# A change to a kernel

A Trainium2 kernel in raw Bass. Each change is traced through the code before it is run; then its result is given, and at the end why.

## The inputs

From the reference program:

~~~python
D_MODEL = 1024
BATCH = 1
SEQ = 1024
DEPTH = 2
DEC_BATCH = 8
DEC_SEQ = 1
PAST_LEN = 4096
PAGE_SIZE = 128
N_AB = (DEPTH + 1) // 2
N_C = DEPTH // 2
SB_HEADS = 8
SB_HEAD_DIM = 64
SB_WIDTH = SB_HEADS * SB_HEAD_DIM
SB_BLOCK = 128
SB_LOGIT_BIAS_INIT = -8.0
GDN_HEADS = 4
GDN_DK = 128
GDN_DV = 128
GDN_WIDTH = GDN_HEADS * GDN_DV
GDN_CONV_DIM = GDN_HEADS * (2 * GDN_DK + GDN_DV)
CONV_W = 4
GDN_CHUNK = 64
AB_SIZES = (SB_WIDTH, SB_WIDTH, SB_WIDTH, SB_WIDTH, GDN_CONV_DIM, GDN_WIDTH, GDN_HEADS, GDN_HEADS)
AB_IN = 4 * SB_WIDTH + GDN_CONV_DIM + GDN_WIDTH + 2 * GDN_HEADS
AB_OUT = SB_WIDTH + GDN_WIDTH
RET_HEADS = 4
RET_DK = D_MODEL // RET_HEADS
RET_DV = 2 * D_MODEL // RET_HEADS
RET_WIDTH = RET_HEADS * RET_DV
RET_CHUNK = 128
ROPE_BASE = 10000.0
C_SIZES = (RET_HEADS * RET_DK, RET_HEADS * RET_DK, RET_WIDTH, RET_WIDTH)
C_IN = 2 * RET_HEADS * RET_DK + 2 * RET_WIDTH
MEM_LEN = 256
XA_HEADS = 4
XA_HEAD_DIM = D_MODEL // XA_HEADS
NORM_EPS = 1e-6
~~~

The reference program's inputs, by name, type and shape:

~~~text
x_prompt: float32 [1, 1024, 1024]
x_sample: float32 [8, 1, 1024]
mem_prompt: float32 [1, 256, 1024]
cache_sb_k: float32 [1, 320, 128, 8, 64]
cache_sb_v: float32 [1, 320, 128, 8, 64]
state_gdn: float32 [1, 8, 4, 128, 128]
state_gdn_conv: float32 [1, 8, 3, 1536]
state_ret: float32 [1, 8, 4, 256, 512]
cache_mem_k: float32 [2, 8, 256, 4, 256]
cache_mem_v: float32 [2, 8, 256, 4, 256]
page_table: int32 [8, 32]
norm_mix_g: float32 [2, 1024]
norm_xa_g: float32 [2, 1024]
w_in_ab: float32 [1, 1024, 4104]
sb_logit_bias: float32 [1, 8]
conv_w_gdn: float32 [1, 4, 1536]
gdn_a_log: float32 [1, 4]
gdn_dt_bias: float32 [1, 4]
gdn_norm_g: float32 [1, 128]
w_out_ab: float32 [1, 1024, 1024]
w_in_c: float32 [1, 1024, 6144]
ret_norm_g: float32 [1, 512]
w_out_c: float32 [1, 2048, 1024]
xa_wq: float32 [2, 1024, 1024]
xa_wk: float32 [2, 1024, 1024]
xa_wv: float32 [2, 1024, 1024]
xa_wo: float32 [2, 1024, 1024]
norm_final_g: float32 [1024]
~~~

## The kernel

This version passes the check below. Parts that the changes do not touch are left out, as marked.

~~~python
import concourse.bass as bass
import numpy as np
from concourse import mybir
from contextlib import ExitStack
from dataclasses import dataclass
D = 1024
T = 1024
S = 8
NT = T + S
MEM = 256
PAST_PAGES = 32
PAGE = 128
# ... lines 13 to 17 left out
KT = D // 128
NCH = 3
# ... lines 20 to 29 left out
C_Q, C_K, C_V, C_PLAIN, C_Z, C_TILES = 0, 8, 16, 32, 32, 48
# ... lines 31 to 56 left out
    on = (p // 32 == p % 32 // 8) & (np.arange(512)[None, :] // 64 == p % 8)
# ... lines 58 to 84 left out
class Kit:
# ... lines 86 to 95 left out
        for kt in range(KT):
            sp.dma_start(self.y[:, kt, :], src[tile0 + kt, :, 0:CH]).then_inc(self.y_in[kt], 16)
    def early_cross(self, xq, kv, kv0, mem_k, s0, layer):
        def then(sp, t, mm_done, done, stored):
# ... lines 100 to 113 left out
        return then
# ... lines 115 to 143 left out
def pair_views(k, hi, lo):
    t1 = (hi[:, 0:4, CH:2 * CH], lo[:, 0:4, CH:2 * CH])
# ... lines 146 to 152 left out
def linear(k, w, w0, n_tiles, hi, lo, funcs, out, next_weights, beside):
# ... lines 154 to 157 left out
    with ExitStack() as ctx:
        def sem(name):
            return k.semaphore(k.name(name))
# ... lines 161 to 163 left out
        t1, t2, t4 = pair_views(k, hi, lo)
        t3 = (t3_words[:, 0], t3_words[:, 1])
        b11, b21, b22 = ((m[0], m[1]) for m in ((hi[:, 0:4, 0:CH], lo[:, 0:4, 0:CH]), (hi[:, 4:8, 0:CH], lo[:, 4:8, 0:CH]),
                                                (hi[:, 4:8, CH:2 * CH], lo[:, 4:8, CH:2 * CH])))
# ... lines 168 to 180 left out
        whole = {HALF_A11: r11, HALF_A12: r12, HALF_A22: r22, HALF_S2: f2, HALF_S1: f1, HALF_S3: f3, HALF_A21: r21,
                 HALF_S4: f4}
# ... lines 183 to 200 left out
        assert funcs[0][1] is AF.Copy and funcs[1][1] is AF.Silu
# ... lines 202 to 205 left out
        def _(sp):
# ... lines 207 to 216 left out
            for i in range(P):
# ... lines 218 to 222 left out
                else:
                    sp.wait_ge(lo_done, nth[i, HALF_A21])
                    sp.wait_ge(s_done, 4 * (i + 1))
                    k.early_weights(sp, next_weights)
# ... lines 227 to 370 left out
        def _(pe):
            def product(o, ws, xs, first, final, more=False):
                for t in range(4):
                    a, b = 128 * t, 128 * t + 128
                    pe.matmul(o, ws[0][:, a:b], xs[0][:, t, :], start=first and t == 0, stop=False, skip_group_check=more)
                    pe.matmul(o, ws[0][:, a:b], xs[1][:, t, :], start=False, stop=False, skip_group_check=more)
                    last = pe.matmul(o, ws[1][:, a:b], xs[0][:, t, :], start=False, stop=final and t == 3,
                                     skip_group_check=more)
                return last
            std_top = (hi[:, 0:4, 2 * CH:NT], lo[:, 0:4, 2 * CH:NT])
            std_bottom = (hi[:, 4:8, 2 * CH:NT], lo[:, 4:8, 2 * CH:NT])
# ... lines 382 to 392 left out
                if i:
                    pe.wait_ge(out21, i)
                else:
                    pe.wait_ge(t4_lo, 1)
                product(D_, a22, t4, True, True).then_inc(mm_done, 1)
                pe.wait_ge(copy_done, i + 1)
                product(A, a12, b21, False, True, more=True).then_inc(mm_done, 1)
                pe.wait_ge(lo_done, nth[i, HALF_S2])
                if i:
                    pe.wait_ge(u3_done, i)
                product(B, s2, t2, True, True).then_inc(mm_done, 1)
                pe.wait_ge(lo_done, nth[i, HALF_S1])
                if i:
                    pe.wait_ge(out12, i)
                product(E, s1_s4, t1, True, True).then_inc(mm_done, 1)
                pe.wait_ge(lo_done, nth[i, HALF_S3])
                pe.wait_ge(u2_done, i + 1)
                if i == 0:
                    pe.wait_ge(t3_lo, 1)
                product(B, s3, t3, False, True, more=True).then_inc(mm_done, 1)
                pe.wait_ge(lo_done, nth[i, HALF_A21])
                if i:
                    pe.wait_ge(out_std1, i)
                product(F1, a21, std_top, True, False)
                product(F1, a22, std_bottom, False, True).then_inc(mm_done, 1)
                pe.wait_ge(lo_done, nth[i, HALF_S4])
                pe.wait_ge(out22, i + 1)
                product(E, s1_s4, b22, False, True, more=True).then_inc(mm_done, 1)
        for u in range(2):
            k.raw_n[u] += n_tiles // 2
@dataclass
class Pass:
    w: object
    w0: int
# ... lines 427 to 433 stand in the diff
    RAW = 2
    PASS = NCH * KT
    N = PASS * len(passes)
    LOADS = [p for p in passes if p.load]
    R = len(LOADS)
    RES = PASS * R
    SQ0 = RES - PASS
    NORMED = final is not None or R < len(passes)
    RATE = 2 if final else 1
    END = N + (KT if final else 3)
    gain, g_col = (final[0:2] if final else passes[-1].norm or (None, 0))
    with ExitStack() as ctx:
        def sb(name, shape, dt=f32):
            return ctx.enter_context(nc.sbuf_tensor(k.name(name), shape, dt))
        def sem(name):
            return k.semaphore(k.name(name))
        raw, loaded, w_seen = k.raw, k.raw_in, list(k.raw_n)
        y, y_in, y_seen = k.y, k.y_in, list(k.y_n)
        w_hi, w_lo = (k.w_halves[:, KT * KT * 128 * j:KT * KT * 128 * (j + 1)].rearrange("p (t n) -> p t n", t=KT)
                      for j in range(2))
        sq = sb("sq", [128, 2, CH])
        scaled_x = sb("scaled", [128, 4, CH])
# ... lines 456 to 461 stand in the diff
             "w_hi_done", "w_lo_done", "mm_done", "x_hi_done", "x_lo_done", "resid_done", "sq_done", "add_done", "sum_done",
             "log_done", "r_done", "scaled_done", "n_hi_done", "n_lo_done", "out_done", "first_high", "first_low"))
        def cols(c):
            return slice(CH * c, CH * c + CH)
        def chunk_of(n):
            return n // KT % NCH
        def acc(n):
            return ps[:, n % BANKS, 0:CH]
        def sum_at(n):
            c = (n - SQ0) // KT - 1
            return c if NORMED and 0 <= c < NCH and (n - SQ0) % KT == (3 if n < N else 2) else None
        def norm_at(n):
            found = []
            for c in range(NCH):
                first = SQ0 + KT * (c + 1) + (4 if SQ0 + KT * (c + 1) < N else 3)
                if NORMED and first <= n < first + KT // RATE:
                    found += [(c, RATE * (n - first) + j) for j in range(RATE)]
            return found
        def weight_at(n):
            found = [m for m in (n + 2,) if 2 <= m < KT]
            for p in range(1, len(passes)):
                t = n - 1 - (PASS * p - KT)
                if 0 <= t < KT:
                    found.append(KT * p + t)
            return found
# ... lines 487 to 492 stand in the diff
            return scaled_x[:, kt % 4, :] if spill is None else k.x[:, kt, cols(c)]
        FIRST_TILE = (slice(0, 2 * 128), slice(2 * 128, KT * 128))
        def split_low(eng, m):
            eng.wait_ge(hi_done, m)
            return eng.tensor_tensor(w_lo[:, m % KT, :], raw[:, m % RAW, :], w_hi[:, m % KT, :].bitcast(f32), ALU.subtract)
        block = ctx.enter_context(nc.Block())
        @block.sync
        def _(sp):
            def weights(m):
                if m >= RAW:
                    sp.wait_ge(*low(m - RAW))
                p = passes[m // KT]
                sp.dma_start(raw[:, m % RAW, :], p.w[p.w0 + m % KT]).then_inc(loaded[m % RAW], 16)
            def inputs(q, kt):
                if q >= 1:
                    sp.wait_ge(x_lo_done, KT * (q - 1) + kt + 1)
                src, tile0 = LOADS[q // NCH].load
                sp.dma_start(y[:, kt, :], src[tile0 + kt, :, cols(q % NCH)]).then_inc(y_in[kt], 16)
            def store(n):
                j = n - RES
                sp.wait_ge(out_done, j + 1)
                p = passes[n // PASS]
                sp.dma_start(p.out[n % KT, :, cols(chunk_of(n))], y[:, j % 4, :]).then_inc(stored[j % 4], 16)
            def store_final(c, kt):
                sp.wait_ge(scaled_done, KT * c + kt + 1)
                sp.dma_start(final[2][kt - 1:kt + 1, :, cols(c)].rearrange("t p n -> p t n"),
                             scaled_x[:, (kt - 1) % 4:(kt - 1) % 4 + 2, :]).then_inc(stored[kt // 2 % 2], 16)
            if not ready:
                for kt in range(KT):
                    inputs(0, kt)
            for n in range(END):
                at = load_at(n)
                if at:
# ... lines 526 to 531 stand in the diff
                    m = n - 2
                    sp.wait_ge(resid_done, m + 1)
                    sp.dma_start(spill[m % KT, :, cols(chunk_of(m))], k.x[:, m % KT, cols(chunk_of(m))]
                                 ).then_inc(spilled[chunk_of(m)], 16)
                if next_weights and n == N - KT + 2:
                    sp.wait_ge(*low(KT * len(passes) - 1))
                    k.early_weights(sp, next_weights)
                if then and N - KT < n <= N:
                    then(sp, n - 1 - (N - KT), mm_done, n, stored)
                if final:
                    for c, kt in norm_at(n):
                        if kt % 2:
                            store_final(c, kt)
            if final:
                for u in range(2):
                    sp.wait_ge(stored[u], 16 * NCH * KT // 4)
            elif R < len(passes):
                for u in range(4):
                    sp.wait_ge(stored[u], 16 * (N - RES) // 4)
        @block.scalar
        def _(act):
            def high(m):
                act.wait_ge(loaded[m % RAW], 16 * (w_seen[m % RAW] + m // RAW + 1))
                if m >= KT:
                    act.wait_ge(mm_done, PASS * (m // KT) - KT + m % KT + 1)
                act.copy(w_hi[:, m % KT, :], raw[:, m % RAW, :]).then_inc(hi_done, 1)
            def input_high(q, kt):
                act.wait_ge(y_in[kt], 16 * (y_seen[kt] + q + 1))
                if q >= NCH:
                    act.wait_ge(mm_done, KT * (q - NCH) + KT)
                act.copy(hi[:, kt, cols(q % NCH)], y[:, kt, :]).then_inc(x_hi_done, 1)
            def square(n):
                j, t = n - SQ0, n % KT
                add = (KT - 1) * (j // KT) + t - 1
                act.wait_ge(resid_done, n + 1)
                if t and add >= 2:
                    act.wait_ge(add_done, add - 1)
                act.activation(sq[:, add % 2, :] if t else k.sumsq[:, cols(chunk_of(n))], k.x[:, t, cols(chunk_of(n))],
# ... lines 570 to 578 left out
            def normed_high(c, kt):
                act.wait_ge(scaled_done, KT * c + kt + 1)
                act.copy(hi[:, kt, cols(c)], normed(c, kt)).then_inc(n_hi_done, 1)
            def term_high(j, free):
                act.wait_ge(pre_done, free)
                act.wait_ge(mm_done, N - KT)
                act.copy(pair_views(k, hi, lo)[j][0], quarter(k, j, j)).then_inc(t_hi_done, 1)
# ... lines 586 to 594 left out
                input_high(0, part)
            input_high(0, 2)
            high(1)
            for kt in range(3, KT):
                input_high(0, kt)
            act.preload_act_table_set("natural_log_exp_and_others")
            for n in range(END):
                if sum_at(n) is not None:
                    inverse_root(sum_at(n))
                if RES < n <= N:
                    evacuate(n - 1)
                at = load_at(n)
                if at:
                    input_high(*at)
                for m in weight_at(n):
                    high(m)
                if SQ0 < n <= RES:
                    square(n - 1)
                if not final:
                    for c, kt in norm_at(n):
                        normed_high(c, kt)
                if spill is not None and n == N - 7:
                    term_high(1, 3)
                    term_high(0, 1)
        @block.gpsimd
        def _(pool):
            for m in range(1, KT * len(passes)):
                split_low(pool, m).then_inc(lo_done, 1)
        @block.vector
        def _(dve):
            def input_low(q, kt):
                dve.wait_ge(x_hi_done, KT * q + kt + 1)
                c = q % NCH
                dve.tensor_tensor(lo[:, kt, cols(c)], y[:, kt, :], hi[:, kt, cols(c)].bitcast(f32),
# ... lines 629 to 634 stand in the diff
                j, t = n - SQ0, n % KT
                add = (KT - 1) * (j // KT) + t - 1
                dve.wait_ge(sq_done, j + 1)
                if add:
                    dve.wait_ge(add_done, add)
                s = k.sumsq[:, cols(chunk_of(n))]
                dve.tensor_tensor(s, s, sq[:, add % 2, :], ALU.add).then_inc(add_done, 1)
            def scaled(c, kt):
                done = KT * c + kt
                dve.wait_ge(r_done, c + 1)
                if spill is not None:
                    dve.wait_ge(spilled[c], 16 * KT)
                if done >= 4 and final:
                    dve.wait_ge(stored[kt // 2 % 2], 16 * (done // 4))
                if done >= 4 and not final and spill is None:
                    dve.wait_ge(n_lo_done, done - 3)
                dve.scalar_tensor_tensor(normed(c, kt), k.x[:, kt, cols(c)], gain[:, g_col + kt:g_col + kt + 1],
                                         rstd[:, c % 2, :], ALU.mult, ALU.mult).then_inc(scaled_done, 1)
            def normed_low(c, kt):
                dve.wait_ge(n_hi_done, KT * c + kt + 1)
                dve.tensor_tensor(lo[:, kt, cols(c)], normed(c, kt), hi[:, kt, cols(c)].bitcast(f32),
                                  ALU.subtract).then_inc(n_lo_done, 1)
            def term(j):
                dst = ((0, 0), (0, 1), (1, 1), (1, 0))[j]
                a, b = (((0, 1), (0, 0)), ((1, 1), (0, 1)), ((1, 1), (0, 0)), ((1, 1), (1, 0)))[j]
                if j:
                    dve.wait_ge(pre_done, j)
                else:
                    dve.wait_ge(n_lo_done, 2 * KT)
                dve.tensor_tensor(quarter(k, *dst), quarter(k, *a), quarter(k, *b), ALU.subtract).then_inc(pre_done, 1)
            def term_low(j, n):
                dve.wait_ge(t_hi_done, n)
                view = pair_views(k, hi, lo)[j]
                dve.tensor_tensor(view[1], quarter(k, j, j), view[0].bitcast(f32), ALU.subtract).then_inc(t_lo_done, 1)
# ... lines 669 to 675 left out
            for n in range(END):
# ... lines 677 to 683 left out
                if not final:
# ... lines 685 to 688 left out
                if spill is not None and N - 11 <= n < N - 7:
                    term(n - (N - 11))
            if spill is not None:
# ... lines 692 to 694 left out
        def _(pe):
# ... lines 696 to 701 left out
            def product(n, kt):
                t, c, a, b = n % KT, chunk_of(n), kt * 128, kt * 128 + 128
                h, l = hi[:, kt, cols(c)], lo[:, kt, cols(c)]
# ... lines 705 to 718 left out
            for n in range(2, END):
                if sum_at(n) is not None:
# ... lines 721 to 723 left out
                if n % PASS < KT:
                    pe.wait_ge(*low(KT * (n // PASS) + n % KT))
# ... lines 726 to 733 left out
        for u in range(RAW):
            k.raw_n[u] += KT * len(passes) // RAW
        for kt in range(KT):
# ... lines 737 to 744 left out
def sb_prompt(k, ab, og, cache_k, cache_v, keep):
# ... lines 746 to 773 left out
    with ExitStack() as ctx:
        def sb(name, shape, dt=f32):
            return ctx.enter_context(nc.sbuf_tensor(k.name(name), shape, dt))
        def sem(name):
            return k.semaphore(k.name(name))
# ... lines 779 to 797 left out
        acc_done, sum_done, a_done, av_done, og_done, stored, zeroed = (
            sem(x) for x in ("acc", "sum", "a", "av", "og", "stored", "zeroed"))
# ... lines 800 to 806 left out
        def _(sp):
# ... lines 808 to 813 left out
            def store(p):
                sp.wait_ge(og_done, 2 * p + 2)
                sp.dma_start(og[p][:, 0:T], gated[:, :]).then_inc(stored, 16)
# ... lines 817 to 846 left out
            sp.dma_start(og[0:4, :, T:NT].rearrange("t p n -> p t n"), s_gated[:, :, :]).then_inc(s_stored, 16)
# ... lines 848 to 1148 left out
def head(k, x_t, mem_t, tables, w_ab, w_mem, gains, g_col, hi, lo, ab, mem_kv, keep):
# ... lines 1150 to 1156 left out
    with ExitStack() as ctx:
        def sb(name, shape, dt=f32):
            return ctx.enter_context(nc.sbuf_tensor(k.name(name), shape, dt))
        def sem(name):
            return k.semaphore(k.name(name))
# ... lines 1162 to 1214 left out
        def _(act):
# ... lines 1216 to 1239 left out
            for n in range(N):
# ... lines 1241 to 1246 left out
                if NORM_AT <= n < NORM_AT + KT:
                    kt = n - NORM_AT
                    act.wait_ge(y_done, kt + 1)
                    act.copy(hi[:, kt, :], x[:, kt, :]).then_inc(x_hi_done, 1)
                evacuate(n)
        @block.vector
        def _(dve):
# ... lines 1254 to 1257 left out
            def scaled(kt):
                dve.scalar_tensor_tensor(x[:, kt, :], x[:, kt, :], gains[:, g_col + kt:g_col + kt + 1], rstd[:, :],
                                         ALU.mult, ALU.mult).then_inc(y_done, 1)
            def low_input(kt):
                dve.wait_ge(x_hi_done, kt + 1)
                dve.tensor_tensor(lo[:, kt, :], x[:, kt, :], hi[:, kt, :].bitcast(f32),
# ... lines 1264 to 1287 left out
        def _(pe):
            pe.wait_ge(mem_lo_done, 1)
            for n in range(N):
                kind, t = HEAD_ORDER[n]
                pe.wait_ge(lo_done, n + 1)
                if same_bank(n) is not None:
# ... lines 1294 to 1297 left out
                mov, chunks, width = ((m_hi, m_lo), 1, MEM) if kind == "mem" else ((hi, lo), NCH, CH)
# ... lines 1299 to 1323 left out
def sample_buffers(k, ctx):
    nc, f32 = k.nc, k.f32
    def sb(name, shape, dt=f32):
        return ctx.enter_context(nc.sbuf_tensor(k.name(name), shape, dt))
# ... lines 1328 to 1339 left out
def weave(k, w_ab, hi, lo, ab, cache_k, cache_v, page_table, bias, keep):
# ... lines 1341 to 1350 left out
    with ExitStack() as ctx:
        def sb(name, shape, dt=f32):
            return ctx.enter_context(nc.sbuf_tensor(k.name(name), shape, dt))
        def sem(name):
            return k.semaphore(k.name(name))
# ... lines 1356 to 1565 left out
        def _(pe):
# ... lines 1567 to 1583 left out
            def chunk(n, c):
# ... lines 1585 to 1589 left out
                for kt in range(KT):
                    x, y = kt * 128, kt * 128 + 128
                    h, l = hi[:, kt, c * CH:c * CH + CH], lo[:, kt, c * CH:c * CH + CH]
# ... lines 1593 to 1635 left out
def gdn_front(k, ab, conv, conv_w, conv_buf, conv_s, a_log, dt_bias, beta, cols, gs, gc_rows):
# ... lines 1637 to 1640 left out
    with ExitStack() as ctx:
        def sb(name, shape):
            return ctx.enter_context(nc.sbuf_tensor(k.name(name), shape, f32))
        def sem(name):
            return k.semaphore(k.name(name))
# ... lines 1646 to 1655 left out
        w_in, small_in, zeroed, diag_done, chain, conv_done, pe_conv_done, chain_s, tail_done = (
            sem(n) for n in ("w_in", "small_in", "zeroed", "diag", "chain", "conv", "pe_conv", "chain_s", "tail"))
# ... lines 1658 to 1680 left out
        order = [m for pair in zip(range(NQK // GROUP), range(NQK // GROUP, N // GROUP)) for m in pair]
# ... lines 1682 to 1769 left out
        def _(dve):
# ... lines 1771 to 1827 left out
            for t in range(NQK):
# ... lines 1829 to 1832 left out
                dve.tensor_scalar(a, x[:, t, 0:T], w[:, t, 0:1], None, ALU.mult).then_inc(chain, 1)
                for j in range(1, TAPS):
                    dve.wait_ge(chain, (TAPS - 1) * t + j)
                    dve.scalar_tensor_tensor(a, x[:, t, j:j + T], w[:, t, j:j + 1], a, ALU.mult,
                                             ALU.add).then_inc(chain if j < TAPS - 1 else conv_done, 1)
# ... lines 1838 to 1898 left out
def gdn(k, ab, conv, conv_ends, og, gains, a_log, dt_bias, state_in, state_p, state_s, copies, next_weights):
    nc, ALU, AF, f32, ps = k.nc, k.ALU, k.AF, k.f32, k.ps
    NG = NCK * GH
    with ExitStack() as ctx:
        def sb(name, shape):
            return ctx.enter_context(nc.sbuf_tensor(k.name(name), shape, f32))
        beta = sb("beta", [128, NCK + 1, GH])
        cols = sb("cols", [128, 4, NG])
        gs = sb("gs", [128, 2, GH * S])
        with nc.sbuf_tensor(k.name("gc_rows"), [128, NG, 128], f32) as gc_rows:
            gdn_front(k, ab, conv, *conv_ends, a_log, dt_bias, beta, cols, gs, gc_rows)
            gdn_delta(k, conv, og, gains, ab, beta, cols, gs, gc_rows, state_in, state_p, state_s, copies, next_weights)
def gdn_delta(k, conv, og, gains, ab, beta, cols, gs, gc_rows, state_in, state_p, state_s, copies, next_weights):
# ... lines 1912 to 1917 left out
    with ExitStack() as ctx:
        def sb(name, shape):
            return ctx.enter_context(nc.sbuf_tensor(k.name(name), shape, f32))
        def sem(name):
            return k.semaphore(k.name(name))
# ... lines 1923 to 1933 left out
            sem(n) for n in ("kt", "vt", "kbed", "kd", "vbd", "w", "u", "wc", "uc", "er", "qe"))
# ... lines 1935 to 1996 left out
        def _(sp):
            def load(dst, j, i, landed):
# ... lines 1999 to 2003 left out
            def load_states(h):
                sp.dma_start(st[:, h], state_in[:, h].rearrange("s p n -> p s n")).then_inc(st_in[h], 16)
            def store_out(c):
                sp.wait_ge(out_done, c + 1)
                sp.dma_start(og[GH:2 * GH, :, CHUNK * c:CHUNK * c + width(c)].rearrange("t p n -> p t n"),
# ... lines 2009 to 2011 left out
            def store_states(h):
                sp.wait_ge(st_done, 2 * h + 2)
                sp.dma_start(state_s[:, h].rearrange("s p n -> p s n"), st[:, h]).then_inc(st_stored, 16)
            load(kk, 1, 0, loaded)
            load(q, 0, 0, loaded)
            load(v, 2, 0, v_in)
# ... lines 2018 to 2024 left out
            k.early_weights(sp, next_weights)
            for h in range(2, GH):
                load_states(h)
            for i in range(NI):
                a = 2 * i - 2
                if i + 1 < NI:
                    sp.wait_ge(kt_done, i + 1)
                    sp.wait_ge(qk_done, i + 1)
                    load(kk, 1, i + 1, loaded)
                    sp.wait_ge(qe_done, i + 1)
                    load(q, 0, i + 1, loaded)
# ... lines 2036 to 2042 left out
                if i + 1 < NI:
                    sp.wait_ge(vt_done, i + 1)
                    load(v, 2, i + 1, v_in)
# ... lines 2046 to 2050 left out
            sp.dma_start(state_p, s[:, NCK % 2]).then_inc(p_stored, 16)
# ... lines 2052 to 2059 left out
        def _(dve):
# ... lines 2061 to 2099 left out
            def normed(c):
# ... lines 2101 to 2109 left out
                dve.scalar_tensor_tensor(out[:, c % 2, :, 0:w], y[:, :, 0:w], gains[:, G_GDN:G_GDN + 1],
# ... lines 2111 to 2468 left out
def cross_attend(k, xq, kv, kv0, mem_k, mem_v, s0, og, layer):
# ... lines 2470 to 2483 left out
    with ExitStack() as ctx:
        def sb(name, shape):
            return ctx.enter_context(nc.sbuf_tensor(k.name(name), shape, f32))
        def sem(name):
            return k.semaphore(k.name(name))
# ... lines 2489 to 2516 left out
        def _(sp):
# ... lines 2518 to 2532 left out
            def store(n):
                sp.wait_ge(oc_done, n + 1)
                sp.dma_start(og[2 * (n // PER):2 * (n // PER) + 2, :, BT * (n % PER):BT * (n % PER) + BT]
# ... lines 2536 to 2549 left out
            k.early_inputs(sp, og, 0)
            store(NBATCH - 1)
            sp.wait_ge(so_done, 1)
            sp.dma_start(og[0:KT, :, T:NT].rearrange("t p n -> p t n"), so[:, :, :]).then_inc(so_stored, 16)
# ... lines 2554 to 2755 left out
            act.copy(so[:, :, :].rearrange("p f s -> p (f s)"), ps[:, 7, 0:KT * S]).then_inc(so_done, 1)
def rotary_tiles(k):
    rope, x, *qk = (k.w_words[:, 2 * NT * j:2 * NT * (j + 1)].rearrange("p (t n) -> p t n", t=2) for j in range(6))
    return rope, x, k.w_words[:, 12 * NT:13 * NT].rearrange("p (t n) -> p t n", t=2), qk
def rotate_part(k, pool, i, n, cs, x, t, dst, parts, rotated):
    ALU = k.ALU
    half, z = i // 2 % 2, slice(NT // 2 * (i % 2), NT // 2 * (i % 2 + 1))
    a, b, op = ((0, 1, ALU.subtract), (1, 0, ALU.add))[half]
    if n:
        pool.wait_ge(rotated, n)
    pool.tensor_tensor(t[:, 0], x[:, a, z], cs[:, 0, z], ALU.mult).then_inc(parts, 1)
    pool.tensor_tensor(t[:, 1], x[:, b, z], cs[:, 1, z], ALU.mult).then_inc(parts, 1)
    pool.wait_ge(parts, 2 * n + 2)
    pool.tensor_tensor(dst[:, half, z], t[:, 0], t[:, 1], op).then_inc(rotated, 1)
def first_rotation(k, pool, stored, cc, rope, tiles):
    cs, x, t, qk = tiles
    table, x_in, parts, rotated = (k.semaphore(k.name(n)) for n in ("table", "rot_in", "rot_products", "rotated"))
    def load(j):
        pool.dma_start(x[:, :, :], cc[(C_Q, C_K)[j]:(C_Q, C_K)[j] + 2].rearrange("t p n -> p t n")).then_inc(x_in, 16)
    def part(n):
        if n % 4 == 0:
            pool.wait_ge(x_in, 16 * (n // 4 + 1))
        rotate_part(k, pool, n % 4, n, cs, x, t, qk[n // 4], parts, rotated)
    def later(i):
        if i == 1:
            pool.wait_ge(table, 16)
        if 1 <= i <= 8:
            part(i - 1)
        if i == 4:
            for st in stored:
                pool.wait_ge(st, 16)
            pool.wait_ge(rotated, 4)
            load(1)
    pool.dma_start(cs[:, :, :], rope).then_inc(table, 16)
# ... lines 2790 to 2796 stand in the diff
    DV = 4
    NV, NG, NSL = 3, 3, 2
    assert NCK == S
    cs, x, t, qk = tiles
    items = []
    for g in range(1, G + 1):
        items.append((g, ("o", g - 1)))
        if g % NCK == 2 and g > NCK:
            items.append((g, ("s", g // NCK - 1)))
    items.append((G + 1, ("s", RH - 1)))
    index = {item: i for i, (_, item) in enumerate(items)}
    def items_at(g):
        return [item for at, item in items if at == g]
    def items_until(g):
        return sum(at <= g for at, _ in items)
    with ExitStack() as ctx:
        def sb(name, shape, dt=f32):
            return ctx.enter_context(nc.sbuf_tensor(k.name(name), shape, dt))
        def sem(name):
            return k.semaphore(k.name(name))
        def word(a, n):
            return k.w_words[:, 13 * NT + a:13 * NT + a + n]
        kz, qx = (word(512 * j, 512).rearrange("p (u t n) -> p u t n", u=2, t=2) for j in range(2))
        inner = word(1024, 256).rearrange("p (u n) -> p u n", u=2)
        so = word(1280, 1024).rearrange("p (s n) -> p s n", s=S)
        sq2, sq1 = (word(2304 + 256 * j, 256).rearrange("p (u n) -> p u n", u=2) for j in range(2))
        so_all = word(2816, DV * S).rearrange("p (s d) -> p d s", d=DV)
        rc = sb("ret_c", [128, RH, RETC_W])
        vt = sb("ret_vt", [128, NV, DV, 128])
        v = sb("ret_v", [128, 2, 512])
        s = sb("ret_s", [128, 2, 2, 512])
        gate, gate_s = sb("ret_gate", [128, NG, DV, 128]), sb("ret_gate_s", [128, RH, DV, S])
        sq, gr, out = (sb(n, [128, 2, DV, 128]) for n in ("ret_sq", "ret_gr", "ret_out"))
        r = sb("ret_r", [128, 2, 128])
        vs, ks = sb("rs_v", [128, RH, DV, S]), sb("rs_k", [128, 2, 2, S])
        sel = sb("rs_sel", [128, 2, S, 128], k.f32r)
        v_hi, v_lo = sb("rs_v_hi", [128, 512], k.f32r), sb("rs_v_lo", [128, 512], k.f32r)
        qz = sb("rs_q_blocks", [128, 2, 2, S, 32])
        old = sb("rs_old", [128, NSL, 2, 512])
        new = sb("rs_new", [128, 2, 2, 512])
        c_in, vs_in, gate_s_in, p_stored = sem("c_in"), sem("vs_in"), sem("gate_s_in"), sem("p_stored")
        v_in, gate_in, old_in = ([sem(f"{n}{u}") for u in range(m)] for n, m in (("v_in", NV), ("gate_in", NG), ("old", NSL)))
        out_stored, new_stored = ([sem(f"{n}{u}") for u in range(2)] for n in ("out_st", "new_st"))
        i_done, in_done, kt_done, kz_done, vt_done, v_done, qx_done, o_done, ds_done, s_done = (
            sem(n) for n in ("i", "inner", "kt", "kz", "vt", "v", "qx", "o", "ds", "s"))
        sq_done, sq2_done, sq1_done, ss_done, log_done, r_done, gr_done, out_done = (
            sem(n) for n in ("sq", "sq2", "sq1", "ss", "log", "r", "gr", "out"))
        rows_done, scaled, new_done, so_done, so_rows_done, all_done, all_copied = (
            sem(n) for n in ("rows", "scaled", "new", "so", "so_rows", "so_all", "so_copied"))
# ... lines 2846 to 2852 stand in the diff
        def k_of(h):
            return qk[2 * (h % 2) + 1]
        def at(g):
            return g // NCK, g % NCK, slice(CHUNK * (g % NCK), CHUNK * (g % NCK) + CHUNK)
        def width(item):
            return CHUNK if item[0] == "o" else S
        def source(item):
            return ps[:, 3 + item[1] % 2, :].rearrange("p (d n) -> p d n", d=DV) if item[0] == "o" else so_all
        block = ctx.enter_context(nc.Block())
        @block.sync
        def _(sp):
            def values(g):
                h, c, cols = at(g)
                if g >= NV:
                    sp.wait_ge(vt_done, g - NV + 1)
                sp.dma_start(vt[:, g % NV], cc[C_V + 4 * h:C_V + 4 * h + 4, :, cols].rearrange("t p n -> p t n")
                             ).then_inc(v_in[g % NV], 16)
            def gates(g):
                h, c, cols = at(g)
                if g >= NG:
                    sp.wait_ge(gr_done, index["o", g - NG] + 1)
                sp.dma_start(gate[:, g % NG], cc[C_Z + 4 * h:C_Z + 4 * h + 4, :, cols].rearrange("t p n -> p t n")
                             ).then_inc(gate_in[g % NG], 16)
            def state(g):
                h, c, cols = at(g)
                if g >= NSL:
                    sp.wait_ge(scaled, g - NSL + 1)
                sp.dma_start(old[:, g % NSL], state_in[c, h].rearrange("t p n -> p t n")).then_inc(old_in[g % NSL], 16)
            def store_state(g):
                h, c, cols = at(g)
                sp.wait_ge(new_done, 2 * g + 2)
                sp.dma_start(state_s[c, h].rearrange("t p n -> p t n"), new[:, g % 2]).then_inc(new_stored[g % 2], 16)
            def store_out(item):
                i = index[item]
                h, a = (item[1] // NCK, CHUNK * (item[1] % NCK)) if item[0] == "o" else (item[1], T)
                sp.wait_ge(out_done, i + 1)
                sp.dma_start(og[4 * h:4 * h + 4, :, a:a + width(item)].rearrange("t p n -> p t n"),
                             out[:, i % 2, :, 0:width(item)]).then_inc(out_stored[i % 2], 16)
            values(0)
            sp.dma_start(vs[:, :, :, :], cc[C_V:C_V + 4 * RH, :, T:NT].rearrange("(h t) p n -> p h t n", h=RH)).then_inc(vs_in, 16)
            sp.dma_start(rc[:, :, :], ret_const.rearrange("h p n -> p h n")).then_inc(c_in, 16)
            state(0)
            values(1)
            gates(0)
            state(1)
            gates(1)
            values(2)
            sp.dma_start(gate_s[:, :, :, :], cc[C_Z:C_Z + 4 * RH, :, T:NT].rearrange("(h t) p n -> p h t n", h=RH)
                         ).then_inc(gate_s_in, 16)
            for g in range(G):
                if g + NV < G:
                    values(g + NV)
                if g + NSL < G:
# ... lines 2906 to 2913 stand in the diff
                    k.early_inputs(sp, og, 0)
                store_state(g)
                for item in items_at(g):
                    store_out(item)
                if g % NCK == NCK - 1:
                    sp.wait_ge(s_done, 2 * g + 2)
                    sp.dma_start(state_p[g // NCK].rearrange("t p n -> p t n"), s[:, (g + 1) % 2]).then_inc(p_stored, 16)
# ... lines 2921 to 2927 stand in the diff
        @block.tensor
        def _(pe):
            def sample_values():
                pe.wait_ge(vs_in, 16)
                for h in range(RH):
                    for d in range(DV):
                        last = pe.matmul(ps[32 * h:32 * h + S, 7, 128 * d:128 * d + 128], vs[:, h, d, :], k.c("ident"), start=True,
                                         stop=True)
                last.then_inc(vr_done, 1)
            def rows(g):
                h, c, cols = at(g)
                if g == 0:
                    pe.wait_ge(vr_hi_done, RH)
                    pe.wait_ge(vr_lo_done, RH)
                if c == 0:
                    pe.wait_ge(sel_done, h + 1)
                if g >= 1:
                    pe.wait_ge(new_done, 2 * g)
                pe.matmul(ps[:, 7, :], sel[:, h % 2, c, :], v_hi[:, :], start=True, stop=False)
                pe.matmul(ps[:, 7, :], sel[:, h % 2, c, :], v_lo[:, :], start=False, stop=True).then_inc(rows_done, 1)
            def sample_out(g):
                h, c, cols = at(g)
                pe.wait_ge(new_done, 2 * g + 2)
                pe.wait_ge(in_done, min(g + 3, G))
                if g >= 1:
                    pe.wait_ge(so_rows_done, g)
                if c == 0:
                    pe.wait_ge(qz_done, h + 1)
                for d in range(DV):
                    for j in range(2):
                        last = pe.matmul(ps[32 * d:32 * d + 32, 0, SO:SO + 128], qz[:, h % 2, j, c, :],
                                         new[:, g % 2, j, 128 * d:128 * d + 128], start=(j == 0), stop=(j == 1))
                last.then_inc(so_done, 1)
            def samples_by_feature(h):
# ... lines 2962 to 3053 left out
        def _(dve):
# ... lines 3055 to 3112 left out
            def gated_out(item):
# ... lines 3114 to 3117 left out
                for d in range(DV):
                    gc = G_RET + d
                    last = dve.scalar_tensor_tensor(out[:, i % 2, d, 0:w], source(item)[:, d, :], gains[:, gc:gc + 1],
# ... lines 3121 to 3232 left out
        def _(pool):
# ... lines 3234 to 3245 left out
            def load(h, j):
# ... lines 3247 to 3250 left out
                pool.dma_start(x[:, :, :], cc[t0:t0 + 2].rearrange("t p n -> p t n")).then_inc(x_in, 16)
            load(1, 0)
            for g in range(G):
# ... lines 3254 to 3256 left out
                if h < RH:
                    for i in ROTATE_AT[g % NCK]:
# ... lines 3259 to 3265 left out
                        if i == 3:
                            load(h, 1)
                        if i == 7 and h + 1 < RH:
                            load(h + 1, 0)
            for item in items_at(G) + items_at(G + 1):
                scaled_gate(item)
INPUTS = ["x_t", "mem_t", "consts", "sb_mask", "rope", "ret_const", "w_ab", "w_oab", "w_c", "w_oc", "w_xq", "w_xo",
          "w_mem", "gains", "conv_w", "sb_bias", "a_log", "dt_bias", "page_table", "cache_k", "cache_v", "gdn_state",
          "gdn_conv", "ret_state", "mem_k", "mem_v"]
OUTPUTS = {
# ... lines 3276 to 3278 left out
    "ret_p": (RH, 2, 128, 512), "ret_s": (S, RH, 2, 128, 512),
    "mem_kv_t": (32, 128, MEM),
}
G_MIX, G_XA, G_FINAL, G_GDN, G_RET, G_W = 0, 16, 32, 40, 41, 45
def trunk_program(nc, ins, outs, upto=99):
# ... lines 3284 to 3292 left out
    with ExitStack() as ctx:
        def scratch(n, shape):
            return nc.dram_tensor(n, shape, f32, kind="Internal").ap()
        ab = scratch("ab", (AB_TILES, 128, NT))
        cc = scratch("cc", (C_TILES, 128, NT))
        og = scratch("og", (16, 128, NT))
        xq = scratch("xq", (KT, 128, NT))
        conv = scratch("conv", (12, 128, NT))
        xs = scratch("xs", (KT, 128, NT))
# ... lines 3302 to 3304 left out
        gains = ctx.enter_context(nc.sbuf_tensor("gains_sb", [128, G_W], f32))
        k.sb_mask = sb_mask
        k.c = lambda n: consts[:, CONST[n][0]:CONST[n][1]]
        def halves(tokens):
            hi = nc.sbuf_tensor(name("in_hi"), [128, KT, tokens], k.f32r)
            lo = nc.sbuf_tensor(name("in_lo"), [128, KT, tokens], k.f32r)
            return hi, lo
        AF = k.AF
        with ExitStack() as stack:
            keep = sample_buffers(k, stack)
            a, b = halves(NT)
            with a as hi, b as lo:
                head(k, ins["x_t"], ins["mem_t"], ((gains[:, :], ins["gains"]), (consts[:, :], ins["consts"]),
                                                   (sb_mask[:, :], ins["sb_mask"])),
                     ins["w_ab"], ins["w_mem"], gains, G_MIX, hi, lo, ab, outs["mem_kv_t"], keep)
                weave(k, ins["w_ab"], hi, lo, ab, ins["cache_k"], ins["cache_v"], ins["page_table"], ins["sb_bias"], keep)
            sb_prompt(k, ab, og, ins["cache_k"], ins["cache_v"], keep)
        with nc.sbuf_tensor("residual_halves", [128, KT, NT], k.f32r) as k.x_halves:
            pass
        x = ctx.enter_context(nc.sbuf_tensor("residual", [128, KT, NT], f32))
# ... lines 3325 to 3331 left out
        gdn(k, ab, conv, (ins["conv_w"], ins["gdn_conv"], outs["conv_s"]), og, gains, ins["a_log"], ins["dt_bias"], ins["gdn_state"], outs["gdn_p"], outs["gdn_s"], [
            (x[:, :, :], ins["x_t"].rearrange("t p n -> p t n")),
            (outs["sb_k_t"], ab[AB_K:AB_K + 4]), (outs["sb_v_t"], ab[AB_V:AB_V + 4]),
            (outs["conv_p"], ab[AB_QKV:AB_QKV + 12, :, T - 3:T])], (ins["w_oab"], 0))
        if upto < 5:
            return
        with nc.sbuf_tensor("in_raw_halves", [128, KT, CH], k.f32r) as k.y_halves:
            pass
        k.y = ctx.enter_context(nc.sbuf_tensor("in_raw", [128, KT, CH], f32))
        with nc.sbuf_tensor("w_halves", [128, 2 * KT * KT * 128], k.f32r) as k.w_halves:
            pass
        k.w_words = ctx.enter_context(nc.sbuf_tensor("w_words", [128, 2 * KT * KT * 128], f32))
        def project_out(*passes, **options):
            a, b = halves(NT)
            with a as hi, b as lo:
                chain(k, passes, hi, lo, **options)
        def queries(layer):
            return Pass(ins["w_xq"], KT * layer, norm=(gains, G_XA + KT * layer), out=xq)
        def attention_next(layer):
            return {"next_weights": (ins["w_xo"], KT * layer),
                    "then": k.early_cross(xq, outs["mem_kv_t"], 16 * layer, ins["mem_k"], S * layer, layer)}
        def cross_attention(layer):
            cross_attend(k, xq, outs["mem_kv_t"], 16 * layer, ins["mem_k"], ins["mem_v"], S * layer, og, layer)
        def attended(layer):
            return Pass(ins["w_xo"], KT * layer, load=(og, 0))
        project_out(Pass(ins["w_oab"], 0, load=(og, 0)), queries(0), **attention_next(0))
        cross_attention(0)
        if upto < 6:
            return
        tiles = rotary_tiles(k)
        a, b = halves(NT)
        with a as hi, b as lo:
            chain(k, (attended(0), Pass(ins["w_c"], 0, norm=(gains, G_MIX + KT), out=cc)), hi, lo, ready=True,
                  next_weights=(ins["w_c"], KT), spill=xs)
# ... lines 3366 to 3375 stand in the diff
def weight_tiles(w):
    kk, f = w.shape
    pad = -f % 128
    if pad:
        w = np.concatenate([w, np.zeros((kk, pad), w.dtype)], axis=1)
        f += pad
    return np.ascontiguousarray(w.reshape(kk // 128, 128, f // 128, 128).transpose(2, 1, 0, 3).reshape(f // 128, 128, kk))
def to_tiles(rows):
    n, f = rows.shape
    return np.ascontiguousarray(rows.T.reshape(f // 128, 128, n))
def from_tiles(t):
    return np.ascontiguousarray(t.reshape(-1, t.shape[-1]).T)
def kernel(**inputs):
    import concourse.bacc as bacc
    from concourse.bass_utils import run_bass_kernel_spmd
    arrays = layout(inputs)
    nc = bacc.Bacc("TRN2", target_bir_lowering=False, num_devices=1)
    ins = {n: nc.dram_tensor(f"in_{n}", arrays[n].shape, mybir.dt.from_np(arrays[n].dtype), kind="ExternalInput").ap()
           for n in INPUTS}
    outs = {n: nc.dram_tensor(f"out_{n}", shape, mybir.dt.float32, kind="ExternalOutput").ap()
            for n, shape in OUTPUTS.items()}
    trunk_program(nc, ins, outs)
    r = run_bass_kernel_spmd(nc, [{f"in_{n}": arrays[n] for n in INPUTS}], core_ids=[0])
    got = {n: np.asarray(r.results[0][f"out_{n}"]) for n in OUTPUTS}
    return unpack(got)
def layout(inputs):
    i = {n: np.asarray(v) for n, v in inputs.items()}
    w = i["w_in_ab"][0]
    cuts = np.cumsum([0, 512, 512, 512, 512, 1536, 512, 4, 4])
    q, kk, v, z, qkv, gz, ga, gb = (w[:, cuts[j]:cuts[j + 1]] for j in range(8))
    gates = np.concatenate([ga, gb, np.zeros((D, 120), w.dtype)], axis=1)
    a = {}
    a["x_t"] = to_tiles(np.concatenate([i["x_prompt"][0], i["x_sample"][:, 0]], axis=0))
    a["mem_t"] = to_tiles(i["mem_prompt"][0])
# ... lines 3410 to 3413 left out
    a["ret_const"] = retention_tables()
# ... lines 3415 to 3417 left out
    a["w_oc"] = np.concatenate([weight_tiles(i["w_out_c"][0][:D]), weight_tiles(i["w_out_c"][0][D:])], axis=0)
# ... lines 3419 to 3421 left out
    cols = [i["norm_mix_g"].reshape(16, 128), i["norm_xa_g"].reshape(16, 128), i["norm_final_g"].reshape(8, 128),
            i["gdn_norm_g"].reshape(1, 128), i["ret_norm_g"].reshape(4, 128)]
    a["gains"] = np.ascontiguousarray(np.concatenate(cols, axis=0).T)
# ... lines 3425 to 3433 left out
    a["ret_state"] = i["state_ret"][0].reshape(S, RH, 2, 128, 512)
# ... lines 3435 to 3437 left out
def unpack(got):
# ... lines 3439 to 3443 left out
    return (y[:T].reshape(1, T, D), y[T:].reshape(S, 1, D),
            kv[:T].reshape(1, 1, T, SBH, SBD), vv[:T].reshape(1, 1, T, SBH, SBD),
            np.ascontiguousarray(got["gdn_p"].transpose(1, 0, 2)).reshape(1, 1, GH, 128, 128), np.ascontiguousarray(conv_p),
            got["ret_p"].reshape(1, 1, RH, 256, 512),
# ... lines 3448 to 3450 left out
            got["ret_s"].reshape(1, S, RH, 256, 512))
~~~

## The check

Each version is built for the chip and then run in the instruction-level simulator with its race detector on. The run must end, and the outputs must be finite and agree with the reference within bounds. A version can fail by a data race, a semaphore race, a deadlock, NaN or inf, wrong values, a read of memory that it has not written, or a refusal by the build. The simulator fills memory that was never written with NaN and refuses most reads of bytes that still belong to an earlier tile.

## Change 1, to the kernel above

~~~diff
--- before.py
+++ after.py
@@ -427,7 +427,7 @@
     load: tuple = None
     norm: tuple = None
     out: object = None
-def chain(k, passes, hi, lo, final=None, ready=False, next_weights=None, then=None, spill=None):
+def chain(k, passes, hi, lo, final=None, ready=False, next_weights=None, then=None, spill=None, restore=None):
     k.recycle()
     nc, ALU, AF, f32, f32r, ps = k.nc, k.ALU, k.AF, k.f32, k.f32r, k.ps
     BANKS, SUM_BANK = 6, 6
@@ -456,6 +456,7 @@
         rstd = sb("rstd", [128, 2, CH])
         stored = [sem(f"stored{u}") for u in range(4)]
         spilled = [sem(f"spilled{c}") for c in range(NCH)]
+        restored = [sem(f"restored{kt}") for kt in range(KT)]
         pre_done, t_hi_done, t_lo_done = (sem(n) for n in ("t_words", "t_hi", "t_lo"))
         (hi_done, lo_done, mm_done, x_hi_done, x_lo_done, resid_done, sq_done, add_done, sum_done, log_done, r_done, scaled_done,
          n_hi_done, n_lo_done, out_done, first_high, first_low) = (sem(n) for n in (
@@ -487,6 +488,8 @@
         def load_at(n):
             q = n // KT + 1
             return (q, n % KT) if q < NCH * R else None
+        def restore_at(n):
+            return range(4 * n, 4 * n + 4) if n < 2 else range(n + 6, n + 7) if n + 6 < PASS else ()
         def low(m):
             return (lo_done, m) if m else (first_low, 2)
         def normed(c, kt):
@@ -526,6 +529,12 @@
                     inputs(*at)
                 for m in weight_at(n):
                     weights(m)
+                if restore is not None:
+                    for m in restore_at(n):
+                        if m >= KT:
+                            sp.wait_ge(restored[m % KT], 16 * (m // KT))
+                        sp.dma_start(k.x[:, m % KT, cols(chunk_of(m))], restore[m % KT, :, cols(chunk_of(m))]
+                                     ).then_inc(restored[m % KT], 16)
                 if RES < n <= N:
                     store(n - 1)
                 if spill is not None and 2 <= n < RES + 2:
@@ -629,6 +638,8 @@
                                   ALU.subtract).then_inc(x_lo_done, 1)
             def resid(n):
                 dve.wait_ge(mm_done, n + 1)
+                if restore is not None and n < PASS:
+                    dve.wait_ge(restored[n % KT], 16 * (n // KT + 1))
                 x = k.x[:, n % KT, cols(chunk_of(n))]
                 dve.tensor_tensor(x, acc(n), x, ALU.add).then_inc(resid_done, 1)
             def add_squares(n):
@@ -2790,7 +2801,7 @@
     load(0)
     return later
 ROTATE_AT = ((0,), (1, 2), (3,), (4,), (5,), (6,), (7,), ())
-def retention(k, cc, og, gains, ret_const, state_in, state_p, state_s, tiles, xs):
+def retention(k, cc, og, gains, ret_const, state_in, state_p, state_s, tiles):
     k.recycle(40)
     nc, ALU, AF, f32, ps = k.nc, k.ALU, k.AF, k.f32, k.ps
     G = RH * NCK
@@ -2846,7 +2857,6 @@
         zeroed, vr_done, vr_hi_done, vr_lo_done, sel_done, ks_done, qz_done = (
             sem(n) for n in ("zeroed", "vr", "vr_hi", "vr_lo", "sel", "ks", "qz"))
         x_in, parts, rotated = sem("rot_in"), sem("rot_products"), sem("rotated")
-        residual_in = sem("residual_in")
         SO, SS, SA = 128, 256, 384
         def q_of(h):
             return qk[2 * (h % 2)]
@@ -2906,8 +2916,6 @@
                     state(g + NSL)
                 if g + 2 < G:
                     gates(g + 2)
-                if g == 2:
-                    sp.dma_start(k.x[:, :, :], xs.rearrange("t p n -> p t n")).then_inc(residual_in, 16)
                 if g == G - NCK:
                     for u in range(2):
                         sp.wait_ge(out_stored[u], 16 * sum(i % 2 == u for i in range(index["s", 1] + 1)))
@@ -2921,7 +2929,6 @@
             for item in items_at(G) + items_at(G + 1):
                 store_out(item)
             sp.wait_ge(p_stored, 16 * RH)
-            sp.wait_ge(residual_in, 16)
             for u in range(2):
                 sp.wait_ge(out_stored[u], 16 * sum(i % 2 == u for i in range(len(items))))
                 sp.wait_ge(new_stored[u], 16 * (G // 2))
@@ -3366,10 +3373,10 @@
             linear(k, ins["w_c"], KT, C_TILES - KT, hi, lo, ((C_PLAIN - KT, AF.Copy), (C_TILES - C_PLAIN, AF.Silu)),
                    cc[KT:C_TILES], (ins["w_oc"], 0),
                    lambda pool, stored: first_rotation(k, pool, stored, cc, ins["rope"], tiles))
-        retention(k, cc, og, gains, ins["ret_const"], ins["ret_state"], outs["ret_p"], outs["ret_s"], tiles, xs)
+        retention(k, cc, og, gains, ins["ret_const"], ins["ret_state"], outs["ret_p"], outs["ret_s"], tiles)
         if upto < 7:
             return
-        project_out(Pass(ins["w_oc"], 0, load=(og, 0)), Pass(ins["w_oc"], KT, load=(og, KT)), queries(1), ready=True,
+        project_out(Pass(ins["w_oc"], 0, load=(og, 0)), Pass(ins["w_oc"], KT, load=(og, KT)), queries(1), ready=True, restore=xs,
                     **attention_next(1))
         cross_attention(1)
         project_out(attended(1), final=(gains, G_FINAL, outs["y_t"]), ready=True)
~~~

### Trace

1. Hunks in order.
   - `chain` gains `restore=None`.
   - Eight semaphores `restored[kt]` are created in every `chain` call.
   - `restore_at(n)` yields tile indices.
   - The SP loop issues DMAs from `restore` (DRAM `xs`) into `k.x`, incrementing `restored[m % KT]`.
   - `resid(n)` waits on `restored` for `n < PASS`.
   - `retention` loses its `xs` argument, the semaphore `residual_in`, the one large DMA at `g == 2` and the final wait.
   - The calls change to match: `restore=xs` goes to the third `project_out`.

2. Names and signatures. `project_out(*passes, **options)` forwards to `chain(k, passes, hi, lo, **options)`, so `restore=xs` arrives beside `ready`, `next_weights` and `then`, with no duplicate keyword. `xs` is scratch `(KT, 128, NT)`. The retention call drops its last argument and the signature drops it too. The printed uses of `xs` and `residual_in` in `retention` are all removed.

3. Constants of the restoring chain. There are three passes, two with loads: PASS = 3*8 = 24, N = 72, R = 2, RES = 48, SQ0 = 24, END = 75. Only tiles 0..23 of pass 0 need the old residual; pass 1 adds onto what pass 0 wrote.

4. Does `restore_at` cover every tile once?
   - n=0 gives 0..3 and n=1 gives 4..7.
   - n=2 gives range(8, 9), so 8; n=9 gives 15; n=17 gives 23.
   - n=18 has n+6 = 24, not below PASS, so it is empty.
   That makes 24 tiles, each once, and column slices `cols(chunk_of(m))` with `m // 8 % 3` = 0, 1, 2 cover 3*344 = 1032 = NT. Source and destination are both [128, 344] f32, HBM to SBUF on the SP queue, which is a plain legal copy.

5. Semaphore values.
   - `restored[0]` is incremented by m = 0, 8, 16. Before m = 8, SP waits for 16; before m = 16 it waits for 32. Only one DMA is ever in flight per semaphore.
   - The Trainium skill's DMA page warns that two in-flight DMAs on one semaphore can satisfy a wait with mixed completions. `sp.wait_ge(restored[m % KT], 16 * (m // KT))` excludes that.
   - `resid(0)` waits for 16, `resid(8)` for 32, `resid(23)` for 48 on `restored[7]`. Each wait matches the tile it is about to read.

6. Could the restore DMA overwrite a sum already formed? Tile m of chunk c is written by DMA m only. `resid(m)` waits for exactly that DMA. DMAs m+8 and m+16 go to other column ranges. The bytes of `k.x[:, t, cols(c)]` are next touched by `resid` in pass 1 (n = 24..47), after that tile's pass 0 `resid` in DVE program order; that relation is not altered here. `square(n)` runs for n >= 24 after `resid_done >= n + 1`. `scaled` reads `k.x` and, with `spill` None, writes `scaled_x`. No unordered toucher is found.

7. Is `xs` complete before it is read? In the spilling chain R = 1 and RES = 24, so the spill DMAs run for m = 0..23, each adding 16 to `spilled[chunk]`. `dve.wait_ge(spilled[c], 16 * KT)` stands before every `scaled(c, kt)`, and `norm_at` visits c = 0, 1, 2. All 24 stores have landed before that chain's block ends, and `linear` and `retention` follow. The read is ordered after the write.

8. Is `k.x` used by something between, or still in use when the restore starts? In the spilling chain, `normed` writes `k.x`, and `linear` reads quarters and halves of that region. Those accesses end with `linear`'s block, and `retention` ran between with its own load of `k.x` at g = 2, which is now gone. The rotary tiles live in `k.w_words`. The restore starts even later than the removed load did, so no earlier reader remains in flight. The printed parts of `retention` contain no other use of `k.x`.

9. Does the removal drop a wait that covered something else? `residual_in` counted only the removed DMA. The `out_stored`, `new_stored` and `p_stored` waits remain. `k.early_inputs(sp, og, 0)` keeps its own `out_stored` waits.

10. Can the new DVE wait close a cycle with SP? SP in iteration n first runs `inputs(n // 8 + 1, n % 8)`, which waits for `x_lo_done >= n + 1`.
    - n = 0: this is the split of input (0, 0), part of chunk 0, which every product of chunk 0 needs, so it cannot depend on `resid(0)`. `weights(2)` waits for `(first_low, 2)`, needed by product 0 too. Then restores 0..3 are issued.
    - n = 1: `weights(3)` waits for `lo_done` 1 and restores 4..7 follow.
    - n = 8: SP waits for `x_lo_done` 9, the split of input (1, 0). `load_at(0)` is (1, 0), so DVE performs it near its iteration 0, with at most `resid(0)` or so before it; that was restored at SP iteration 0.
    - n = 17: `x_lo_done` 18 belongs near DVE iteration 9, needing restored tiles up to about 9, issued at SP n = 3. `weights(8)` waits for `lo_done` 6, of the first weight group. Restore 23 is then issued.
    The DVE loop body lines are left out, but the margin is about eight iterations for n >= 8.

11. Weights and banks. `weight_at(17)` is m = 8, whose `high` waits for `mm_done` 17, meaning product 16. With six banks that product needs `resid(10)`, hence restore 10, issued at SP n = 4. At n = 19 SP waits for `low(8)`, which needs that product, but every restore was issued by n = 17. No cycle. The restore's own waits look only at DMAs issued at least one iteration before (m = 8 at n = 2 waits for m = 0).

12. Other chains. With `restore` None, both new `if` tests are false, so the two-pass and final chains change only by eight unused semaphores.

13. Space and semaphores. No SBUF is added. Per `chain` the printed count goes from 4 + 3 + 3 + 17 = 27 to 35. `retention` has over 50, so a single section may hold more than 35. The rule of `k.recycle` and the pool it draws on are left out, so the total cannot be formed. On recycling, `restored` ends at 48 with each increment awaited by `resid`, so no late increment could hit a cleared semaphore.

14. Weighing. The riskiest new access is the DMA into `k.x` beside the DVE add; it is closed by `dve.wait_ge(restored[n % KT], 16 * (n // KT + 1))` together with the one-in-flight wait on SP. Coverage, values and progress all hold. The remaining doubt is the unseen semaphore budget and the unseen DVE loop order. The forecast is a pass.

Verdict before the run: it passes the check (chance of passing: 87 in 100).

### Result

The version passed the check. It also gave the right result on a Trainium2 chip.

## Why change 1 passed

A near version failed with a data race:

~~~text
RaceCondition: Single-core race (core 0)
WRITE(residual) without proper synchronization with prior op WRITE(residual) that updates restored6_591 to 16, but this WRITE only waited on restored6_591 >= 0 since its last clear or decrement (24 increments before that are not counted). Both are SDMA packets (numbered per (queue, engine) ring, over the whole run, in the order their producers registered them): prior is packets on HWDGE queue of SP (qSPDynamicHW) engines 0,1,2,3,4,5,6,7,8,9,10,11,12,13,14,15 (#1121 on engine 0); current is packets on HWDGE queue of SP (qSPDynamicHW) engines 0,1,2,3,4,5,6,7,8,9,10,11,12,13,14,15 (#1125 on engin [cut]
[cut]
~~~

From that version to this one:

~~~diff
--- before.py
+++ after.py
@@ -490,5 +490,5 @@
             return (q, n % KT) if q < NCH * R else None
         def restore_at(n):
-            return range(4 * n, 4 * n + 4) if n < 2 else range(n + 4, n + 5) if n + 4 < PASS else ()
+            return range(4 * n, 4 * n + 4) if n < 2 else range(n + 6, n + 7) if n + 6 < PASS else ()
         def low(m):
             return (lo_done, m) if m else (first_low, 2)
~~~

The tightest place is the reload of `k.x` by SP, where each `restored[kt]` serves three tiles. `restore_at` must name each of the 24 tiles once, and no two DMAs may be in flight on one `restored` semaphore. `range(n + 6, n + 7)` does the first: n = 0 and 1 give 0..7, n = 2 gives 8, n = 17 gives 23. `sp.wait_ge(restored[m % KT], 16 * (m // KT))` does the second: tile 8 waits for 16 and tile 16 for 32.

The near version had `range(n + 4, n + 5)`. At n = 2 that gives tile 6 and at n = 3 tile 7, both already sent at n = 1. For m below `KT` no wait is made, so the second DMA of tile 6 writes the same bytes of `residual` beside the first. The message says this: the prior write takes `restored6` to 16, and the current one waited only for `>= 0`. The code and the message decide it. The Trainium skill's DMA page agrees that two DMAs on one queue are not ordered and that only the full completion count shows landed data.

On the DVE side, `resid` waits for its own tile's count, 16 to 48, before adding.

The trace in hindsight. The forecast was right. Step 4 decided it, by listing the tiles and finding each once; step 5 added the one-in-flight wait. One detail of step 1 is false: `restore=xs` goes to the second of the three `project_out` calls, which is the third `chain` call, since the spilling chain is called directly. Nothing later rests on that slip. Step 10 rested on the left-out DVE loop body, step 13 on the left-out `k.recycle`, and step 8 on the printed parts of `retention` only. The pass settles those doubts for the build and the simulator: no cycle, enough semaphores, and no race with another user of `k.x` was reported. The chip run gave the right result as well.

To carry over. When one large load is split into per-tile DMAs issued from a schedule function, list the tiles it yields across the boundary between its branches, and check that each appears once and that, where a wait takes a count below a semaphore's total, every later DMA on that semaphore goes out only after that full count.
